# A change to a kernel

A Trainium2 kernel in raw Bass. Each change is traced through the code before it is run; then its result is given, and at the end why.

## The inputs

From the reference program:

~~~python
D_MODEL = 1024
BATCH = 1
SEQ = 512
DEPTH = 2
N_A_LAYERS = DEPTH // 2
N_B_LAYERS = DEPTH - N_A_LAYERS
CONV_WIDTH = 3
D_FF = 2816
N_HEADS = 8
QK_NOPE_DIM = 128
QK_ROPE_DIM = 64
V_HEAD_DIM = 128
Q_LORA_RANK = 512
KV_LORA_RANK = 256
ROPE_THETA = 10000.0
RMS_EPS = 1e-6
Q_BLOCK = 128
DEPTH_2 = 1
HEAD_DIM = 64
A_GROUPS = 4
A_WIDTH = A_GROUPS * HEAD_DIM
CHUNK = 128
B_HEADS = 6
B_WIDTH = B_HEADS * HEAD_DIM
DIL_PAIRS = ((128, 1), (512, 4), (2048, 16))
C_HEADS_PER_GROUP = 2
C_GROUPS = len(DIL_PAIRS)
C_HEADS = C_GROUPS * C_HEADS_PER_GROUP
C_WIDTH = C_HEADS * HEAD_DIM
C_DILATIONS = tuple(d for (w, d) in DIL_PAIRS for _ in range(C_HEADS_PER_GROUP))
N_OFFSETS = DIL_PAIRS[0][0] // DIL_PAIRS[0][1] + 1
MIX_WIDTH = A_WIDTH + B_WIDTH + C_WIDTH
IN_WIDTH = 2 * A_WIDTH + 3 * B_WIDTH + 3 * C_WIDTH
EPS = 1e-6
N_MOD = 6
_drawn_inputs = setup_inputs
def setup_inputs(seed=0):
    out = dict(first_inputs(seed))
    for name, value in second_inputs(seed + 1).items():
        if name != "x":
            out[name + "_2"] = value
    return out
def setup_inputs(seed=0):
    import zlib
    import numpy as np
    out = dict(_drawn_inputs(seed))
    spreads = {}
    factors = {'b_mix_norm': 8.0,
     'b_q_norm': 8.0,
     'kv_in_norm': 8.0,
     'kv_norm': 8.0,
     'ffn_norm': 2.939,
     'g_sgu_2': 5.374,
     'conv_b_2': 4.281,
     'b_sp_2': 2.811}
    for name, (base, spread) in spreads.items():
        noise = np.random.default_rng([zlib.crc32(name.encode()), seed]).standard_normal(out[name].shape)
        drawn = base * np.exp(spread * noise) if base else spread * noise
        out[name] = __import__('jax').numpy.asarray(drawn.astype(out[name].dtype))
    for name, factor in factors.items():
        out[name] = (out[name] * factor).astype(out[name].dtype)
    return out
~~~

## The kernel

This version passes the check below. Parts that the changes do not touch are left out, as marked.

~~~python
from contextlib import ExitStack
import numpy as np
import concourse.bass as bass
from concourse import mybir
F32 = mybir.dt.float32
F32R = mybir.dt.float32r
I32 = mybir.dt.int32
BF16 = mybir.dt.bfloat16
ACT = mybir.ActivationFunctionType
ALU = mybir.AluOpType
AX_X = mybir.AxisListType.X
P = 128
D = 1024
KD = D // P
# ... lines 15 to 25 left out
A_W, B_W, C_W = 256, 384, 384
# ... lines 27 to 33 left out
RAW = 4
# ... lines 35 to 37 left out
LINE = 4 * S
def vec_layout():
    at, out = 0, {}
    for name, n in (("a_mix", KD), ("a_conv", CONV * KD), ("b_mix", KD), ("q_norm", KQ), ("kv_in", KD),
                    ("kv_norm", KKV), ("ffn_norm0", KD), ("ffn_norm1", KD), ("ffn_conv0", CONV * 2 * FF),
                    ("ffn_conv1", CONV * 2 * FF), ("final", KD), ("b_ada", 6 * KD), ("g_mix", KD),
                    ("g_ffn", KD), ("ffn_conv2", CONV * 2 * FF), ("conv_b", 2 * FF), ("g_final", KD),
# ... lines 45 to 57 left out
PHASES = (
    ("A_CH", 16, [1]), ("A_B", 8, [1]), ("A_OUT", 8, [1]),
# ... lines 60 to 64 left out
def schedule():
    t0, m0, done_t, done_m, steps = {}, {}, [], [], 0
    for name, tiles, ends in PHASES:
        t0[name], m0[name] = len(done_t), len(done_m)
        for i in range(tiles):
            n = ends[i % len(ends)]
            for _ in range(n):
                steps += 1
                done_m.append(steps)
            steps += n == 0
# ... lines 75 to 81 stand in the diff
def build(nc, w_tiles, ada_tiles, c_in, x_in, vec_in, const_in, rope_in, mask1_in, mask2_in, gsgu_in, wsp_in, pos_in, out):
    T0, M0, DONE_T, DONE_M = schedule()
    NT = len(DONE_T)
    BY_DVE = halves(T0)
    V = vec_layout()
    C = const_layout()
    ctx = ExitStack()
    with ctx:
        def sb(name, shape, dt=F32, stack=ctx, align=32):
            return stack.enter_context(nc.sbuf_tensor(name, shape, dt, align_bytes=align))
        def sem(name):
            return ctx.enter_context(nc.semaphore(name))
        vec = sb("vec", [P, -(-V["width"] // 16) * 16])
# ... lines 95 to 99 left out
        gsgu = sb("gsgu", [P, A_W])
        nt = sb("nt", [P, 8, 4])
        X = sb("X", [P, KD, S], align=LINE)
        XH = sb("XH", [P, KD, S], F32R, align=LINE)
        XL = sb("XL", [P, KD, S], F32R, align=LINE)
        raw = sb("raw", [P, RAW, TILE])
# ... lines 106 to 109 left out
        rb = sb("rb", [P, S])
        rbl = sb("rbl", [P, S])
# ... lines 112 to 114 left out
        RAB = sb("RAB", [P, 2, S])
        RA, RB = RAB[:, 0, :], RAB[:, 1, :]
# ... lines 117 to 178 left out
        SP = sb("SP", [P, 8, S], F32, st2)
# ... lines 180 to 185 left out
        st.close()
        MB = (AT[:, 0, :], SQ[:, 0, :], AT[:, 1, :], SQ[:, 1, :])
        PB = [SQ[:, 0, :], SQ[:, 1, :], RA[:, :], RB[:, :]]
# ... lines 189 to 195 stand in the diff
        s_lov = sem("s_lov")
        s_pe = sem("s_pe")
        s_ev = sem("s_ev")
        s_ada_in = [sem(f"s_ada_in{i}") for i in range(ADA)]
# ... lines 200 to 205 stand in the diff
        s_acc2 = sem("s_acc2")
        s_ms = sem("s_ms")
        s_ssum = sem("s_ssum")
# ... lines 209 to 211 left out
        s_bc = sem("s_bc")
# ... lines 213 to 264 left out
        s_cp = sem("s_cp")
        s_crs = sem("s_crs")
        s_cn = sem("s_cn")
        s_ct = sem("s_ct")
# ... lines 269 to 274 stand in the diff
            first = V[name][0]
            return vec[:, first + i:first + i + 1] if isinstance(i, int) else vec[:, bass.ds(i + first, 1)]
        def cc(name):
            return cst[:, C[name][0]:C[name][0] + C[name][1]]
# ... lines 279 to 282 left out
        def low_done(t):
            mine = t in BY_DVE
            return (s_lov if mine else s_lo), sum((u in BY_DVE) == mine for u in range(t + 1))
        NORM_CHUNKS = [KD, KD, KD, KKV, KQ, KD, KD, KD, KD]
        N_A, N_F0, N_KV, N_LK, N_LQ, N_F1, N_FIN, N_F2, N_END = range(9)
        SQ0 = [sum(NORM_CHUNKS[:i]) for i in range(10)]
        E_A, E_F0, E_KV, E_Q, E_F1, E_M2, E_F2 = range(7)
        XL0 = [KD * e for e in range(E_M2 + 1)] + [KD * E_M2 + KD // 2]
        RB_AT = {n: i for i, n in enumerate((N_A, N_F0, N_KV, N_LK, N_F1))}
        XLP0 = {E_M2: 0, E_F2: KD // 2}
        NB_KV, NB_Q, NB_M2, NB_F2 = 0, KKV, KKV + KQ, KKV + KQ + KD
        AUX_V, AUX_2 = 0, HEADS
# ... lines 295 to 300 stand in the diff
            return bank[:, :].rearrange("p (g q) -> p g q", g=2)
        def block_a(a):
            return a // 8 * 2 + a % 2, a % 8 // 2
        STEPS_B = []
# ... lines 305 to 312 left out
        BANK_R = (5, 6)
# ... lines 314 to 351 left out
        def _(sp):
            def load(t):
                slot = t % RAW
                if t >= RAW:
                    sp.wait_ge(*low_done(t - RAW))
                sp.dma_start(raw[:, slot, :], w_tiles[t]).then_inc(s_raw[slot], 16)
            def load_ada(n, m):
                if m == 0:
                    sp.wait_ge(s_hl, FF * (n + 1))
                else:
                    sp.wait_ge(s_ada, ADA * (KD * n + m))
                for q in range(ADA):
# ... lines 364 to 373 stand in the diff
                    load_crow()
                if t == T0["UP1"] + RAW:
                    sp.wait_ge(s_ol, HEADS)
                    load_crow()
                for n in range(2):
                    down = t - T0[f"DN{n}"]
                    if down == 5:
                        load_ada(n, 0)
                    elif down >= 6 and down % 3 == 0 and down <= 3 * KD:
                        load_ada(n, down // 3 - 1)
                if t == T0["DN0"] + 3 * KD + 2:
# ... lines 385 to 392 stand in the diff
        def _(pool):
            def lo(t, k):
                if isinstance(t, int) and t in BY_DVE:
                    return
# ... lines 397 to 404 left out
            def lo_tiles(first, end):
                start = -(-first // RAW) * RAW
                for t in range(first, min(start, end)):
                    lo(t, t % RAW)
                def four(i):
                    for k in range(RAW):
                        lo(i * RAW + (start + k), k)
                rounds = max(0, (end - start) // RAW)
                repeat(pool, rounds, four, peel=rounds)
                for t in range(start + rounds * RAW, end):
                    lo(t, t % RAW)
            lo_tiles(0, T0["IN2"] + SPL)
            modulated(E_M2)
            pool.wait_ge(s_in["wsp"], 16)
            nc.gpsimd.affine_select(out=WS[:, :, :], in_=WS[:, :, :], compare_op=ALU.is_ge, fill=0.0, base=0,
                                    pattern=[[0, GROUPS], [1, P]], channel_multiplier=-1).then_inc(s_ws, 1)
# ... lines 421 to 432 stand in the diff
                slot = t % RAW
                act.wait_ge(s_raw[slot], i * (16 * per // RAW) + 16 * (t // RAW + 1))
                nc.scalar.activation(WH[t % SPL][:, :], raw[:, slot, :], ACT.Copy).then_inc(s_hi, 1)
# ... lines 436 to 444 left out
            def token_root(n, dim=D):
                act.wait_ge(s_ssum, n + 1 + (n > N_FIN))
                nc.scalar.activation(nt[:, 2, :], ps[4][:, 0:4], ACT.Sqrt, bias=epsc[:, 0:1], scale=1.0 / dim)\
                    .then_inc(s_root, 1)
            def root(n, dim, dst):
                act.wait_ge(s_ssum, n + 1)
                nc.scalar.activation(dst[:, :], ps[4][:, :], ACT.Sqrt, bias=epsc[:, 0:1], scale=1.0 / dim)\
                    .then_inc(s_root, 1)
            def residual(phase, tiles_per_m, gname, n, second=False):
                per = 4 * tiles_per_m
                def body(i):
                    for k in range(4):
                        for j in range(tiles_per_m):
                            ahead(T0[phase] + k * tiles_per_m + j, i, per)
                        m = i * 4 + k
                        act.wait_ge(s_acc, m + (SQ0[n] - 1))
                        act.wait_ge(s_ev, m + (M0[phase] + 1))
                        apart()
                        if gname:
                            nc.scalar.activation(at(XH, m), at(X, m), ACT.Copy, scale=vcol(gname, m))\
                                .then_inc(s_xh, 1)
                        nc.scalar.activation(SQ[:, k % 2, :], at(X, m), ACT.Square).then_inc(s_sq, 1)
                        if second:
                            act.wait_ge(s_acc2, m + 1)
                            apart()
                            nc.scalar.activation(AT[:, k % 2, :], at(X, m), ACT.Square, scale=vcol("final", m))\
                                .then_inc(s_sq2, 1)
                repeat(act, KD // 4, body, peel=KD // 4 if phase == PHASES[-1][0] else 0)
            def up(f, phase, bias):
                w = f"ffn_conv{f}"
                def newest_tap(M, i, dst, src, j):
                    act.wait_ge(s_ev, i * 4 + (M + 1))
                    apart()
                    nc.scalar.activation(dst[:, :], src[:, 2:S + 2], ACT.Copy, scale=vcol(w, j + 4 * FF))\
                        .then_inc(s_tap, 1)
                def hidden_hi(jj):
                    act.wait_ge(s_h, jj + (FF * f + 1))
                    apart()
                    nc.scalar.activation(at(HH, jj), CU[:, :], ACT.Copy).then_inc(s_hh, 1)
                def body(i):
                    for j in range(2):
                        t, M, jj = T0[phase] + 2 * j, M0[phase] + 2 * j, i * 2 + j
# ... lines 487 to 492 left out
                        nc.scalar.activation(CG[:, :], CG[:, :], ACT.Silu, bias=vcol("conv_b", jj) if bias else 0.0)\
# ... lines 494 to 498 left out
                    if isinstance(i, int) and f < 2:
                        act.wait_ge(s_in["c"], 16 * (f + 1))
                        nc.scalar.activation(crow, crow, ACT.Silu).then_inc(s_cact, 1)
                nc.scalar.preload_act_table(ACT.Silu)
                repeat(act, FF // 2, body, peel=1)
                hidden_hi(FF - 1)
# ... lines 505 to 512 stand in the diff
            for m in range(KD):
                if m >= 2:
                    act.wait_ge(s_acc, m - 1)
                nc.scalar.activation(SQ[:, m % 2, :], X[:, m, :], ACT.Square).then_inc(s_sq, 1)
                if m == 4:
                    ahead(T0["A_CH"])
            act.wait_ge(s_set, 1)
            def a_ch(i):
                for k in range(4):
                    if isinstance(i, int) and k == 2:
                        root(N_A, D, rb)
                    if not isinstance(i, int) or k > 0:
                        ahead(T0["A_CH"] + k, i, 4)
            repeat(act, 4, a_ch, peel=1)
            def a_b(i):
                for k in range(4):
                    ahead(T0["A_B"] + k, i, 4)
                    act.wait_ge(s_y, i * 4 + (k + 1))
                    apart()
                    nc.scalar.activation(at(MH, i * 4 + k), CU[:, :], ACT.Copy).then_inc(s_yh, 1)
            repeat(act, 2, a_b)
            residual("A_OUT", 1, "ffn_norm0", N_F0)
            root(N_F0, D, rb)
            up(0, "UP0", False)
            residual("DN0", 3, "kv_in", N_KV)
            ahead(T0["DKV"])
            root(N_KV, D, rb)
            for m in range(KD):
                nc.scalar.activation(QXH[:, m, :], X[:, m, :], ACT.Copy, scale=vcol("b_mix", m)).then_inc(s_xh, 1)
                if m % 4 == 3:
                    ahead(T0["DKV"] + 1 + m // 4)
            for k in range(KKV):
                act.wait_ge(s_ev, M0["DKV"] + k + 1)
                square(N_LK, k, k, CL[:, k, :])
            ahead(T0["DQ"])
            root(N_LK, KV_LORA, rbl)
            ahead(T0["DQ"] + 1)
            for m in range(KKV):
                act.wait_ge(s_nb, NB_KV + m + 1)
                nc.scalar.activation(CLH[:, m, :], CL[:, m, :], ACT.Copy, scale=vcol("kv_norm", m)).then_inc(s_lh, 1)
            for k in range(KQ):
                if k > 1:
                    ahead(T0["DQ"] + k)
                act.wait_ge(s_ev, M0["DQ"] + k + 1)
                square(N_LQ, k, k, QL[:, k, :])
            ahead(T0["UKV"])
            token_root(N_LQ, Q_LORA)
            def take_v(h):
                act.wait_ge(s_aux, AUX_V + h + 1)
                nc.scalar.activation(VT[:, h, :], ps[5 + (AUX_V + h) % 2][:, :], ACT.Copy).then_inc(s_auxev, 1)
            take_v(0)
            take_v(1)
            ahead(T0["UKV"] + 1)
            for k in range(2, 4):
                take_v(2 * k - 2)
                take_v(2 * k - 1)
                if k == 2:
                    for m in range(KQ):
                        act.wait_ge(s_nb, NB_Q + m + 1)
                        nc.scalar.activation(XH[:, m, :], QL[:, m, :], ACT.Copy, scale=vcol("q_norm", m))\
                            .then_inc(s_lh, 1)
                ahead(T0["UKV"] + k)
            take_v(6)
            take_v(7)
            for k in range(6):
                ahead(T0["UQ"] + k)
            def half_hi(n):
                act.wait_ge(s_pv, 4 * n + 4)
                nc.scalar.activation(pair_half(OH, n // 2, n % 2), by_head(ps[n % 2]), ACT.Copy).then_inc(s_oh, 1)
            for a in range(BLOCKS_A):
# ... lines 583 to 586 left out
                nc.scalar.activation(PB[a % 4][:, 0:L], ps[SB[a % 4]][:, 0:L], ACT.Exp,
                                     bias=stat[:, 1, a:a + 1], scale=MLA_SCALE,
                                     accum_out=stat[:, 2, a:a + 1]).then_inc(s_p, 1)
                act.wait_ge(s_rs, a + 1)
                nc.scalar.activation(PB[a % 4][:, 0:L], PB[a % 4][:, 0:L], ACT.Copy,
                                     scale=stat[:, 3, a:a + 1]).then_inc(s_pn, 1)
# ... lines 593 to 597 left out
            root(N_F1, D, rb)
            up(1, "UP1", False)
            residual("DN1", 3, None, N_FIN, second=True)
            act.dma_start(MK1[:, :, :], mask1_in).then_inc(s_in["mask"], 16)
            act.dma_start(MK2[:, :], mask2_in).then_inc(s_in["mask"], 16)
            act.dma_start(WS[:, :, :], wsp_in).then_inc(s_in["wsp"], 16)
            act.dma_start(posi[:, :], pos_in).then_inc(s_in["pos"], 16)
            act.wait_ge(s_ms, 1)
            nc.scalar.activation(nt[:, 2:4, :], nt[:, 0:2, :], ACT.Sqrt).then_inc(s_root, 1)
            def modulated(nb0, shift):
                for m in range(KD):
# ... lines 609 to 612 left out
                    else:
                        ch.link(nc.scalar.activation(MB[m % 4], MB[m % 4], ACT.Identity, bias=b))
                        nc.scalar.activation(XH[:, m, :], MB[m % 4], ACT.Copy).then_inc(s_xh, 1)
# ... lines 616 to 622 left out
            def pair_hi(c):
                act.wait_ge(s_bo, PAIR_END[c] + 1)
                nc.scalar.activation(XH[:, 2 + c, :], ps[BANK_B[c]][:, :], ACT.Copy).then_inc(s_y2h, 1)
            def stick(b):
                if b < BLOCKS_B:
# ... lines 628 to 633 left out
                    ch.link(nc.scalar.activation(E, E, ACT.Exp, scale=-1.0))
# ... lines 635 to 637 left out
                if b - 6 in PAIR_END[:-1]:
                    pair_hi(PAIR_END.index(b - 6))
            for k in range(22):
                ahead(T0["IN2"] + k)
                if k == 6:
                    act.wait_ge(s_arg, 1)
                    nc.scalar.activation(sin_t[:, :], RA[:, :], ACT.Sin, scale=vcol("sin_sign", 0)).then_inc(s_trig, 1)
# ... lines 645 to 650 left out
                if k == 9:
                    act.wait_ge(s_vs, 1)
                    nc.scalar.activation(vst[:, 1, :], vst[:, 0, :], ACT.Sqrt, bias=epsc[:, 0:1], scale=1.0 / HD)\
# ... lines 654 to 658 left out
            def class_hi(r):
                act.wait_ge(s_co, 2 * r + 2)
                nc.scalar.activation(XH[:, 5:8, r::4],
                                     ps[BANK_C[r % 2]][:, 0:3 * P].rearrange("p (c q) -> p c q", c=3),
                                     ACT.Copy).then_inc(s_y2h, 1)
# ... lines 664 to 669 left out
            def window_norm(u):
                act.wait_ge(s_crs, u + 1)
                nc.scalar.activation(PC[u % 3][:, :], PC[u % 3][:, :], ACT.Copy, scale=cstat[:, 3, u:u + 1])\
                    .then_inc(s_cn, 1)
            for b in range(BESIDE, BLOCKS_B + 4):
                stick(b)
                if b == BESIDE + 1:
                    for c in range(A_W // P):
                        act.wait_ge(s_aux, AUX_YA + c + 1)
                        nc.scalar.activation(XH[:, c, :], ps[2 + c][:, :], ACT.Copy).then_inc(s_y2h, 1)
# ... lines 680 to 691 left out
            residual("OUT2", 1, None, N_F2)
            token_root(N_F2)
            modulated(NB_F2, 3)
# ... lines 695 to 700 stand in the diff
            v = nc.vector
            v.memset(epsc[:, 0:1], EPS).then_inc(s_set, 1)
            def zero_pads():
# ... lines 704 to 727 left out
            def residual(phase, tiles_per_m, e, gname, n, gate=None, modulation=None, second=False):
                per = 4 * tiles_per_m
                def body(i):
                    for k in range(4):
                        m, M = i * 4 + k, M0[phase] + k
# ... lines 733 to 736 left out
                        if gate is None:
                            ins = v.tensor_tensor(at(X, m), bank, at(X, m), ALU.add)
                        else:
                            g = gm[:, gate, m:m + 1] if isinstance(m, int) else \
                                gm[:, gate, :][:, bass.ds(m, 1)]
                            ins = v.scalar_tensor_tensor(at(X, m), bank, g, at(X, m), ALU.mult, ALU.add)
                        ins.then_inc(s_ev, 1)
                        if gname:
                            lo_half(at(XH, m), at(XL, m), at(X, m), vcol(gname, m), (s_xh, m + (KD * e + 1)), s_xl)
                        add_square(n, m, k)
                        if second:
                            dve.wait_ge(s_sq2, m + 1)
                            dve.wait_ge(s_acc2, m + 2)
                            v.tensor_tensor(rbl[:, :], rbl[:, :], AT[:, k % 2, :], ALU.add).then_inc(s_acc2, 1)
                repeat(dve, KD // 4, body)
            def conv(dst, src, w, j, chunks, last):
                ch.link(v.tensor_scalar(dst, src[:, 2:S + 2], vcol(w, j + 2 * chunks), None, ALU.mult))
                ch.link(v.scalar_tensor_tensor(dst, src[:, 1:S + 1], vcol(w, j + chunks), dst, ALU.mult, ALU.add))
                last(v.scalar_tensor_tensor(dst, src[:, 0:S], vcol(w, j), dst, ALU.mult, ALU.add))
            def low(t, i):
                dve.wait_ge(s_hi, i * 4 + (t + 1))
                v.tensor_tensor(WL[t % SPL][:, :], raw[:, t % RAW, :], f32(WH[t % SPL][:, :]),
                                ALU.subtract).then_inc(s_lov, 1)
            def up(f, phase, deferred):
                w = f"ffn_conv{f}"
                zero_pads()
                def evict(M, i, pad):
                    product(M, i, 4)
                    if deferred:
                        ins = v.tensor_tensor(pad[:, 2:S + 2], ps[M % 4][:, :], rb[:, :], ALU.mult)
# ... lines 767 to 769 left out
                def older_taps(dst, src, j, n, last):
                    dve.wait_ge(s_tap, n)
                    ch.link(v.scalar_tensor_tensor(dst[:, :], src[:, 1:S + 1], vcol(w, j + 2 * FF), dst[:, :],
                                                   ALU.mult, ALU.add))
                    last(v.scalar_tensor_tensor(dst[:, :], src[:, 0:S], vcol(w, j), dst[:, :], ALU.mult, ALU.add))
# ... lines 775 to 777 left out
                def body(i):
                    for j in range(2):
                        t, M, jj = T0[phase] + 2 * j, M0[phase] + 2 * j, i * 2 + j
# ... lines 781 to 784 left out
                        low(t + SPL, i)
                        older_taps(CG, TG, jj, taps + 1, lambda ins: ins.then_inc(s_gc, 1))
                        evict(M + 1, i, TU)
                        low(t + 1 + SPL, i)
# ... lines 789 to 791 left out
                            ins = v.tensor_tensor(CU[:, :], CU[:, :], CG[:, :], ALU.mult)
                        else:
                            ins = v.scalar_tensor_tensor(CU[:, :], CU[:, :], vcol("conv_b", jj + FF), CG[:, :],
                                                         ALU.add, ALU.mult)
# ... lines 796 to 803 stand in the diff
                add_square(N_A, m, m)
            inverse(N_A, rb)
            def a_ch(i):
                for k in range(2):
                    for half, dst in enumerate((CG, CU)):
                        M = M0["A_CH"] + 2 * k + half
                        product(M, i, 4)
                        v.tensor_tensor(dst[:, :], ps[M % 4][:, :], rb[:, :], ALU.mult).then_inc(s_ev, 1)
# ... lines 812 to 815 left out
            def a_b(i):
                for k in range(4):
                    j, M = i * 4 + k, M0["A_B"] + k
                    product(M, i, 4)
                    v.tensor_tensor(CG[:, :], ps[M % 4][:, :], rb[:, :], ALU.mult).then_inc(s_ev, 1)
# ... lines 821 to 826 left out
            inverse(N_F0, rb)
# ... lines 828 to 830 left out
            inverse(N_KV, rb)
            def spread(dst, src):
                v.tensor_tensor(dst[:, :].rearrange("p (n q) -> p n q", n=4),
                                cc("ident").unsqueeze(1).to_broadcast([P, 4, P]),
                                src.unsqueeze(2).to_broadcast([P, 4, P]), ALU.mult).then_inc(s_dg, 1)
            def token_inverse(n):
                dve.wait_ge(s_root, n + 1)
                ch.link(v.reciprocal(nt[:, 4, :], nt[:, 2, :]))
                spread(RA, nt[:, 4, :])
# ... lines 840 to 845 left out
            def rope(M, dst, scale=1.0, by=None):
# ... lines 847 to 851 left out
                if by is not None:
                    v.tensor_tensor(RA[:, :], x[:, :], by[:, :], ALU.mult).then_inc(s_ev, 1)
                    dve.wait_ge(s_ev, M + 1)
                    x = RA
                for row in range(0, P, 32):
                    other = row ^ 32
                    ch.step(v.scalar_tensor_tensor(RB[row:row + 32, :], x[other:other + 32, :], scale,
# ... lines 859 to 861 left out
                ins = v.scalar_tensor_tensor(RA[:, :], x[:, :], scale, cos_t[:, :], ALU.mult, ALU.mult)
# ... lines 863 to 868 left out
                v.tensor_tensor(dst, RA[:, :], RB[:, :], ALU.add).then_inc(s_qk, 1)
# ... lines 870 to 873 left out
            for m in range(KD):
                lo_half(QXH[:, m, :], QXL[:, m, :], X[:, m, :], vcol("b_mix", m), (s_xh, KD * E_Q + m + 1), s_xl)
            for k in range(KKV):
                product(M0["DKV"] + k)
                v.tensor_tensor(CL[:, k, :], ps[(M0["DKV"] + k) % 4][:, :], rb[:, :], ALU.mult).then_inc(s_ev, 1)
                add_square(N_LK, k, k)
            dve.wait_ge(s_in["rope"], 32)
            rope(M0["DKV"] + KKV, KR[:, :], by=rb)
            inverse(N_LK, rbl)
            for m in range(KKV):
                v.tensor_tensor(CL[:, m, :], CL[:, m, :], rbl[:, :], ALU.mult).then_inc(s_nb, 1)
            for m in range(KKV):
                lo_half(CLH[:, m, :], CLL[:, m, :], CL[:, m, :], vcol("kv_norm", m), (s_lh, m + 1), s_ll)
            for k in range(KQ):
                product(M0["DQ"] + k)
                v.tensor_tensor(QL[:, k, :], ps[(M0["DQ"] + k) % 4][:, :], rb[:, :], ALU.mult).then_inc(s_ev, 1)
                add_square(N_LQ, k, k)
            for t in range(HEADS // 2):
                for g in range(2):
                    h, M = 2 * t + g, M0["UKV"] + 4 * t + 2 * g
# ... lines 894 to 900 left out
                if t == 1:
                    dve.wait_ge(s_bc, 1)
                    for m in range(KQ):
                        v.tensor_tensor(QL[:, m, :], QL[:, m, :], ps[4][:, :], ALU.mult).then_inc(s_nb, 1)
                if t == 2:
                    for m in range(KQ):
                        lo_half(XH[:, m, :], XL[:, m, :], QL[:, m, :], vcol("q_norm", m), (s_lh, KKV + m + 1), s_ll)
            for p in range(HEADS // 2):
                rope(M0["UQ"] + p, QR[:, p, :])
            for h in range(HEADS):
                M = M0["UQ"] + HEADS // 2 + h
                product(M)
                v.tensor_copy(QN[:, h, :], ps[M % 4][:, :]).then_inc(s_ev, 1)
            dve.wait_ge(s_in["const"], 16)
# ... lines 915 to 945 left out
            for half in range(2):
                v.memset(rbl[:, half * (S // 2):(half + 1) * (S // 2)], 0.0).then_inc(s_acc2, 1)
# ... lines 948 to 968 left out
            dve.wait_ge(s_bc, 2)
# ... lines 970 to 985 left out
            dve.wait_ge(s_bc, 3)
# ... lines 987 to 995 left out
            def positions():
                dve.wait_ge(s_in["pos"], 16)
# ... lines 998 to 1040 left out
            def v_norm():
# ... lines 1042 to 1045 left out
                dve.wait_ge(s_in["gsgu"], 16)
# ... lines 1047 to 1063 left out
            def softplus(b):
                kb = STEPS_B[b][1]
                N = S - kb * P
                sp = SP[:, b % 8, :]
# ... lines 1068 to 1070 left out
                v.scalar_tensor_tensor(sp[:, kb * P:S], ZB[b % 6][:, 0:N], 0.0, EB[b % 3][:, 0:N],
# ... lines 1072 to 1082 left out
            def stick(b):
# ... lines 1084 to 1089 left out
                if b - 7 in PAIR_END[:-1]:
                    pair_lo(PAIR_END.index(b - 7))
            for k in range(22):
# ... lines 1093 to 1101 left out
                if k == 3:
                    positions()
                    angle(RA, 0.0)
# ... lines 1105 to 1113 left out
            dve.wait_ge(s_in["mask"], 32)
# ... lines 1115 to 1166 left out
            dve.wait_ge(s_bc, 4)
            modulated(E_F2, NB_F2, 1, 3, ps[4])
            up(2, "UP2", False)
            residual("DN2", 3, None, None, N_END, gate=3)
# ... lines 1171 to 1178 stand in the diff
            def tile_ready(t, i=0, per=0):
                s, n = low_done(t)
                pe.wait_ge(s, i * per + n)
            def bank_free(M, i=0, per=0):
# ... lines 1183 to 1186 left out
            def dot(bank, t, blk, xh, xl, first, last):
                h = WH[t % SPL][:, blk * P:(blk + 1) * P]
                lo = WL[t % SPL][:, blk * P:(blk + 1) * P]
                mm(bank, h, xh, start=first, stop=False)
                mm(bank, h, xl, start=False, stop=False)
                return mm(bank, lo, xh, start=False, stop=last)
            def wide(t, M, i=0, per=0, before=None, src=(XH, XL), ready=True):
                if ready:
                    tile_ready(t, i, per)
                bank_free(M, i, per)
                for k in range(KD):
                    if before:
                        before(k)
                    last = dot(ps[M % 4][:, :], t, k, src[0][:, k, :], src[1][:, k, :], k == 0, k == KD - 1)
                last.then_inc(s_pe, 1)
            def inputs(e):
                if e < E_M2:
                    return lambda k: pe.wait_ge(s_xl, KD * e + k + 1)
                return lambda k: pe.wait_ge(s_xlp, XLP0[e] + k // 2 + 1) if k % 2 else \
                    pe.wait_ge(s_xl, XL0[e] + k // 2 + 1)
            def sum_squares(n):
                pe.wait_ge(s_acc, SQ0[n + 1])
                mm(ps[4][:, :], cc("ones"), acc[:, :], start=True, stop=True).then_inc(s_ssum, 1)
            def token_squares(src, col):
                for n in range(4):
                    last = mm(ps[4][:, col + n:col + n + 1], src[:, n * P:(n + 1) * P], cc("ones")[:, 0:1],
                              start=True, stop=True)
                last.then_inc(s_ssum, 1)
# ... lines 1215 to 1220 stand in the diff
                    wide(T0["A_CH"] + k, M0["A_CH"] + k, i, 4, inputs(E_A) if start and k == 0 else None)
                    if start and k == 2:
                        pe.wait_ge(s_in["const"], 16)
                        sum_squares(N_A)
            repeat(pe, 4, a_ch, peel=1)
            def a_b(i):
                for k in range(4):
                    wide(T0["A_B"] + k, M0["A_B"] + k, i, 4)
            repeat(pe, 2, a_b)
            def out_product(phase, src, ready):
                def body(i):
                    for k in range(4):
                        wide(T0[phase] + k, M0[phase] + k, i, 4, ready if k == 0 else None, src)
                repeat(pe, KD // 4, body)
            out_product("A_OUT", (MH, ML), lambda k: pe.wait_ge(s_yl, k + 1))
            def up(f, phase, e, n):
                def body(i):
                    start = isinstance(i, int)
                    for k in range(4):
                        if start:
                            tile_ready(T0[phase] + k)
                        else:
                            tile_ready(T0[phase] + 4 + k, i - 1, 4)
                        wide(T0[phase] + k, M0[phase] + k, i, 4, inputs(e) if start and k == 0 else None, ready=False)
# ... lines 1245 to 1247 left out
            def down(f, phase):
                def body(i):
                    for k in range(4):
                        M = M0[phase] + k
                        bank_free(M, i, 4)
                        for j in range(3):
                            t = T0[phase] + 3 * k + j
                            if isinstance(i, int):
                                tile_ready(t + 12 * i)
                            else:
                                tile_ready(t + 12, i - 1, 12)
# ... lines 1259 to 1275 left out
            for k in range(3):
                wide(T0["DKV"] + k, M0["DKV"] + k, before=inputs(E_KV) if k == 0 else None)
                if k == 0:
                    sum_squares(N_KV)
            for k in range(KQ):
                wide(T0["DQ"] + k, M0["DQ"] + k, before=inputs(E_Q) if k == 0 else None, src=(QXH, QXL))
                if k == 0:
                    sum_squares(N_LK)
            for t in range(HEADS // 2):
                tile_ready(T0["UKV"] + t)
                for j in range(4):
                    M = M0["UKV"] + 4 * t + j
                    bank_free(M)
                    for k in range(KKV):
                        if t == 0 and j == 0:
                            pe.wait_ge(s_ll, k + 1)
                        last = dot(ps[M % 4][:, :], T0["UKV"] + t, 2 * j + k, CLH[:, k, :], CLL[:, k, :],
# ... lines 1293 to 1297 left out
                    if t == 1 and j == 1:
                        spread(1, ps[4], RA)
                    if t > 0 and j % 2 == 0:
                        h = 2 * (t - 1) + j // 2
                        turn(AUX_V + h, M0["UKV"] + 2 * h + 1)
            for t in range(6):
                tile_ready(T0["UQ"] + t)
                for j in range(2):
                    M = M0["UQ"] + 2 * t + j
                    bank_free(M)
                    for k in range(KQ):
                        if t == 0 and j == 0:
                            pe.wait_ge(s_ll, KKV + k + 1)
                        last = dot(ps[M % 4][:, :], T0["UQ"] + t, KQ * j + k, XH[:, k, :], XL[:, k, :],
                                   k == 0, k == KQ - 1)
                    last.then_inc(s_pe, 1)
                    if t == 0:
                        h = HEADS - 2 + j
                        turn(AUX_V + h, M0["UKV"] + 2 * h + 1)
            pe.wait_ge(s_qk, 1 + HEADS // 2)
            pe.wait_ge(s_ev, M0["WO"])
            pe.wait_ge(s_auxev, AUX_V + HEADS)
            pe.wait_ge(s_m16, 3)
            for a in range(BLOCKS_A + 4):
                if a < BLOCKS_A and a % 2 == 0:
                    for c in (a, a + 1):
# ... lines 1324 to 1327 left out
                        mm(bank[:, 0:L], QN[:, h, qb * P:L], KN[:, h, 0:L], start=True, stop=False)
                        mm(bank[:, L - P:L], mask16[:, 0, :], mask16[:, 1, :], start=False, stop=False,
                           skip_group_check=True)
                    for c in (a, a + 1):
                        h, qb = block_a(c)
                        L, half, bank = (qb + 1) * P, h % 2 * HD, ps[SB[c % 4]]
                        mm(bank[:, 0:L], QR[half:half + HD, h // 2, qb * P:L], KR[half:half + HD, 0:L],
# ... lines 1335 to 1372 left out
            def stick(b):
                late = b < BESIDE
                if b < BLOCKS_B:
# ... lines 1376 to 1382 left out
                    mm(ps[z_bank(b)][:, 0:P], mask16[:, 0, :], mask16[:, 2, :], start=False, stop=True,
# ... lines 1384 to 1388 left out
            def suffix_sums(c):
                h, kb = STEPS_B[c]
                bank, sp, last_c = ps[BANK_R[h % 2]], SP[:, c % 8, :], before_b(c)
# ... lines 1392 to 1397 left out
                if kb < 3:
                    mm(bank[:, mid:S], cc("strict"), SP[:, last_c % 8, mid:S], start=False, stop=True,
                       skip_group_check=True)
                    mm(bank[:, mid:S], cc("tri"), sp[:, mid:S], start=False, stop=True, skip_group_check=True)
                mm(bank[:, kb * P:mid], cc("tri"), sp[:, kb * P:mid], start=True, stop=True,
                   skip_group_check=True).then_inc(s_r, 1)
            def values(c):
# ... lines 1405 to 1409 left out
                mm(ps[BANK_B[h // 2]][half:half + HD, kb * P:S], BV[:, kb, h * HD:(h + 1) * HD],
                   WT[c % 3][:, 0:S - kb * P], start=kb == 3, stop=True, skip_group_check=True)\
                    .then_inc(s_bo, 1)
            def window_logits(u):
                r, half = u // 2, u % 2 * HD
                z1, z2 = ps[BANKS_Z[u % 2][0]], ps[BANKS_Z[u % 2][1]]
                mm(z1[:, :], FT[half:half + HD, 0, r::4], FT[half:half + HD, 3, :], start=True, stop=True)
                for g in (1, 2):
                    last = mm(z2[:, (g - 1) * P:g * P], FT[half:half + HD, g, r::4],
                              FT[half:half + HD, 3 + g, r::4], start=True, stop=True)
                last.then_inc(s_cz, 1)
            def second_trip(k):
                aux, M = AUX_2 + k, M0["IN2"] + k
                if k < N_TOK:
                    turn(aux, M, strided=k in (5, 6))
            for k in range(n_in):
                wide(T0["IN2"] + k, M0["IN2"] + k, before=inputs(E_M2) if k == 0 else None)
                if k >= 1:
                    second_trip(k - 1)
                if k == 12:
                    pe.wait_ge(s_ws, 1)
                    pe.wait_ge(s_vn, 1)
                    for g in range(GROUPS):
                        last = mm(MIXED[g // 2][:, (g % 2) * 256:(g % 2) * 256 + 256]
# ... lines 1434 to 1436 left out
                if k == KEYS_AT:
                    pe.wait_ge(s_ev, M0["IN2"] + KEYS_AT)
# ... lines 1439 to 1442 left out
            pe.wait_ge(s_ev, M0["IN2"] + n_in)
# ... lines 1444 to 1461 left out
            def window_values(b):
# ... lines 1463 to 1467 left out
                for kb in range(4):
                    mm(dst[half:half + HD, 0:P], CV0[:, kb, half:half + HD], PCT[b % 2][:, kb * P:(kb + 1) * P],
                       start=kb == 0, stop=kb == 3)
                for g in (1, 2):
                    last = mm(dst[half:half + HD, g * P:(g + 1) * P],
# ... lines 1473 to 1487 left out
            spread(4, ps[4], RA)
            up(2, "UP2", E_F2, None)
            down(2, "DN2")
            pe.wait_ge(s_acc, SQ0[N_END + 1])
            token_squares(acc, 0)
            spread(5, ps[4], RA)
def constants():
    C = const_layout()
    i = np.arange(P)
    c = np.zeros((P, C["width"]), np.float32)
    def put(name, a):
        c[:, C[name][0]:C[name][0] + C[name][1]] = a
# ... lines 1500 to 1509 left out
    rope = np.stack([np.cos(ang).T[row], np.sin(ang).T[row] * sign[:, None]]).astype(np.float32)
    inv2 = (np.float32(THETA) ** (-np.arange(0, HD, 2, dtype=np.float32) / np.float32(HD))).astype(np.float32)
    mask1 = np.zeros((P, 4, S), np.float32)
# ... lines 1513 to 1519 left out
    return c, rope, mask1, mask2.astype(np.float32), inv2[row][:, None], sign[:, None]
def kernel(**inputs):
    import concourse.bacc as _bacc
    from concourse.bass_utils import run_bass_kernel_spmd as _run
    a = {k: np.asarray(v) for k, v in inputs.items()}
    const, rope, mask1, mask2, inv2, sign = constants()
# ... lines 1526 to 1528 left out
    V = vec_layout()
    parts = {
# ... lines 1531 to 1536 left out
        "conv_b": chunks(a["conv_b_2"]), "g_final": chunks(a["g_final_2"]), "b_sp": a["b_sp_2"][0].T,
        "inv_freq": inv2, "sin_sign": sign,
    }
    vec = np.ascontiguousarray(np.concatenate([parts[n] for n in V if n != "width"], axis=1))
    assert vec.shape == (P, V["width"])
    def tiles(w, cols=None):
# ... lines 1543 to 1545 left out
        if kc > BLK:
            pad = -kc % BLK
            t = np.concatenate([t, np.zeros((n, pad, P, P), t.dtype)], axis=1)
# ... lines 1549 to 1570 left out
    arrays = {
        "w_tiles": w_all, "ada_tiles": np.ascontiguousarray(a["w_ada_2"][0].T).reshape(6 * KD, P, D),
        "c_in": np.ascontiguousarray(np.broadcast_to(a["c_2"][0], (P, D))),
        "x_in": np.ascontiguousarray(a["x"][0].T.reshape(KD, P, S).transpose(1, 0, 2)),
        "vec_in": vec, "const_in": const, "rope_in": rope, "mask1_in": mask1, "mask2_in": mask2,
# ... lines 1576 to 1587 left out
~~~

## The check

Each version is built for the chip and then run in the instruction-level simulator with its race detector on. The run must end, and the outputs must be finite and agree with the reference within bounds. A version can fail by a data race, a semaphore race, a deadlock, NaN or inf, wrong values, a read of memory that it has not written, or a refusal by the build. The simulator fills memory that was never written with NaN and refuses most reads of bytes that still belong to an earlier tile.

## Change 1, to the kernel above

~~~diff
--- before.py
+++ after.py
@@ -75,7 +75,7 @@
             done_t.append(steps)
     return t0, m0, done_t, done_m
 def halves(t0):
-    own = set()
+    own = {0}
     for name in ("UP0", "UP1", "UP2"):
         own |= set(range(t0[name] + SPL, t0[name] + SPL + 2 * FF))
     return own
@@ -189,7 +189,7 @@
         SB = (4, 5, 2, 3)
         ps = [ctx.enter_context(nc.psum_tensor(f"ps{i}", [P, S], F32)) for i in range(8)]
         MIXED = (ps[7], ps[4])
-        s_in = {n: sem(f"s_in_{n}") for n in ("x0", "x1", "x2", "x3", "c", "vec", "const", "rope", "gsgu", "wsp", "mask", "pos")}
+        s_in = {n: sem(f"s_in_{n}") for n in ("x0", "x1", "x2", "x3", "x4", "x5", "x6", "x7", "c", "vec", "const", "rope", "gsgu", "wsp", "mask", "pos")}
         s_raw = [sem(f"s_raw{i}") for i in range(RAW)]
         s_hi = sem("s_hi")
         s_lo = sem("s_lo")
@@ -200,6 +200,9 @@
         s_ada = sem("s_ada")
         s_cact = sem("s_cact")
         s_set = sem("s_set")
+        s_zero = sem("s_zero")
+        s_scaled = sem("s_scaled")
+        s_rsb = sem("s_rsb")
         s_sq = sem("s_sq")
         s_acc = sem("s_acc")
         s_sq2 = sem("s_sq2")
@@ -269,6 +272,7 @@
         s_cc = sem("s_cc")
         s_co = sem("s_co")
         s_fin = sem("s_fin")
+        s_fin_pool = sem("s_fin_pool")
         s_out = sem("s_out")
         block = ctx.enter_context(nc.Block())
         def vcol(name, i):
@@ -295,6 +299,8 @@
         N_TOK = 2 * (A_W // P) + C_W // P + B_W // P
         AUX_YA = AUX_2 + N_TOK
         BLOCKS_A = 4 * HEADS
+        BY_POOL = (5, 6, 7)
+        DONE_ORDER = (0, 1, 2, 5, 3, 6, 4, 7)
         def pair_half(t, p, half):
             return t[:, 2 * p:2 * p + 2, half * 2 * P:(half + 1) * 2 * P]
         def by_head(bank):
@@ -364,10 +370,11 @@
                     sp.dma_start(ADA_SLOT[q], ada_tiles[ADA * (KD * n + m) + q]).then_inc(s_ada_in[q], 16)
             def load_crow():
                 sp.dma_start(crow, c_in).then_inc(s_in["c"], 16)
-            for k in range(RAW):
+            load(0)
+            for m in (1, 3, 5, 7):
+                sp.dma_start(X[:, m, :], x_in[:, m, :]).then_inc(s_in[f"x{m}"], 16)
+            for k in range(1, RAW):
                 load(k)
-                if k < 2:
-                    sp.dma_start(X[:, 4 * k:4 * k + 2, :], x_in[:, 4 * k:4 * k + 2, :]).then_inc(s_in[f"x{2 * k}"], 16)
             for t in range(RAW, NT):
                 load(t)
                 if t == T0["A_OUT"]:
@@ -385,8 +392,11 @@
                     sp.wait_ge(s_ada, ADA * KD)
                     for half in range(2):
                         sp.dma_start(trig[:, half, :], rope_in[half]).then_inc(s_in["rope"], 16)
-            for m in range(KD):
-                sp.wait_ge(s_fin, m + 1)
+            for m in DONE_ORDER:
+                if m in BY_POOL:
+                    sp.wait_ge(s_fin_pool, BY_POOL.index(m) + 1)
+                else:
+                    sp.wait_ge(s_fin, m + 1 - sum(p < m for p in BY_POOL))
                 sp.dma_start(out[:, m, :], X[:, m, :]).then_inc(s_out, 16)
             sp.wait_ge(s_out, 16 * KD)
         @block.gpsimd
@@ -421,12 +431,16 @@
             lo_tiles(T0["IN2"] + SPL, T0["UP2"] + SPL)
             modulated(E_F2)
             lo_tiles(T0["UP2"] + SPL, NT)
+            pool.wait_ge(s_scaled, len(BY_POOL))
+            pool.wait_ge(s_rsb, 1)
+            for m in BY_POOL:
+                nc.gpsimd.tensor_tensor(X[:, m, :], X[:, m, :], rb[:, :], ALU.mult).then_inc(s_fin_pool, 1)
         @block.scalar
         def _(act):
             ch = Chain(act, s_act)
             act.dma_start(vec[:, 0:V["width"]], vec_in).then_inc(s_in["vec"], 16)
-            for m in (1, 3):
-                act.dma_start(X[:, 2 * m:2 * m + 2, :], x_in[:, 2 * m:2 * m + 2, :]).then_inc(s_in[f"x{m}"], 16)
+            for m in (0, 2, 4, 6):
+                act.dma_start(X[:, m, :], x_in[:, m, :]).then_inc(s_in[f"x{m}"], 16)
             act.dma_start(cst[:, :], const_in).then_inc(s_in["const"], 16)
             act.dma_start(gsgu[:, :], gsgu_in).then_inc(s_in["gsgu"], 16)
             def hi(t, i=0, per=0):
@@ -505,8 +519,7 @@
             hi(0)
             act.wait_ge(s_in["vec"], 16)
             for m in range(KD):
-                if m % 2 == 0:
-                    act.wait_ge(s_in[f"x{m // 2}"], 16)
+                act.wait_ge(s_in[f"x{m}"], 16)
                 nc.scalar.activation(XH[:, m, :], X[:, m, :], ACT.Copy, scale=vcol("a_mix", m)).then_inc(s_xh, 1)
                 if m == 3:
                     hi(1)
@@ -695,6 +708,10 @@
             up(2, "UP2", True)
             residual("DN2", 3, None, N_END)
             token_root(N_END)
+            for m in BY_POOL:
+                nc.scalar.activation(X[:, m, :], X[:, m, :], ACT.Copy, scale=vcol("g_final", m)).then_inc(s_scaled, 1)
+            act.wait_ge(s_bc, 5)
+            nc.scalar.activation(rb[:, :], ps[4][:, :], ACT.Copy).then_inc(s_rsb, 1)
         @block.vector
         def _(dve):
             ch = Chain(dve, s_dve)
@@ -796,8 +813,10 @@
                         ins.then_inc(s_h, 1)
                 repeat(dve, FF // 2, body, ch, 6, peel=1)
                 hidden_lo(FF - 1)
+            v.memset(rbl[:, :], 0.0).then_inc(s_zero, 1)
             ch.link(v.memset(acc[:, :], 0.0))
             zero_pads()
+            low(0, 0)
             for m in range(KD):
                 lo_half(XH[:, m, :], XL[:, m, :], X[:, m, :], vcol("a_mix", m), (s_xh, m + 1), s_xl)
             for m in range(KD):
@@ -1171,8 +1190,9 @@
             token_inverse(N_END)
             dve.wait_ge(s_bc, 5)
             for m in range(KD):
-                v.scalar_tensor_tensor(X[:, m, :], X[:, m, :], vcol("g_final", m), ps[4][:, :], ALU.mult, ALU.mult)\
-                    .then_inc(s_fin, 1)
+                if m not in BY_POOL:
+                    v.scalar_tensor_tensor(X[:, m, :], X[:, m, :], vcol("g_final", m), ps[4][:, :], ALU.mult, ALU.mult)\
+                        .then_inc(s_fin, 1)
         @block.tensor
         def _(pe):
             mm = nc.tensor.matmul
@@ -1215,6 +1235,10 @@
             def spread(count, bank, src):
                 pe.wait_ge(s_dg, count)
                 mm(bank[:, :], cc("ones"), src[:, :], start=True, stop=True).then_inc(s_bc, 1)
+            pe.wait_ge(s_zero, 1)
+            zeros = rbl[:, :].bitcast(BF16)
+            for _ in range(14):
+                mm(ps[7][:, 0:3 * P], zeros[:, 0:P], zeros[:, 0:3 * P], start=True, stop=True)
             def a_ch(i):
                 start = isinstance(i, int)
                 for k in range(4):
~~~

### Trace

1. The hunks in order.
- `halves`: `own = {0}` puts tile 0 into `BY_DVE`. It touches every use of `low_done`, the Pool's `lo`, and `s_lo`/`s_lov`.
- `s_in`: keys x4 to x7 are added.
- New semaphores are `s_zero`, `s_scaled`, `s_rsb` and `s_fin_pool`.
- New constants are `BY_POOL = (5, 6, 7)` and `DONE_ORDER`.
- SP: tile 0 is loaded first, then X chunks 1, 3, 5, 7, then tiles 1 to 3. The output loop follows `DONE_ORDER` with two semaphores.
- Pool: a tail multiplies X[5..7] by `rb`.
- ACT: X chunks 0, 2, 4, 6 are loaded one by one, and there is a wait per chunk. A tail scales X[5..7] and copies ps[4] into `rb`.
- DVE: a memset of `rbl`, a call `low(0, 0)`, and a final loop that skips BY_POOL.
- PE: 14 matmuls of bf16 zeros into ps[7] after `s_zero`.

2. X loads. SP issues 1, 3, 5, 7 and ACT issues 0, 2, 4, 6, so each of the eight chunks is loaded once, with its own semaphore at 16. ACT waits `act.wait_ge(s_in[f"x{m}"], 16)` for every m before its XH copy. DVE's `lo_half` reads X[:, m, :] behind `(s_xh, m + 1)`, so it also follows the load. One DMA per semaphore leaves no ambiguous count.

3. Zero matmuls. `rbl` is [P, S] float32, so the bf16 bitcast has 1024 columns; slices of 128 and 384 fit. The memset precedes them by `pe.wait_ge(s_zero, 1)`. The output is 384 fp32 columns of ps[7], 1536 bytes, within one 2 KiB bank, and every matmul has start and stop. `rbl` is next written by `inverse(N_LK, rbl)` or its root, far behind PE work that follows these matmuls in order. The Trainium skill (TensorE page) states that MATMULs start and complete in program order. Nothing fails here.

4. DVE's `low(0, 0)`. It waits `s_hi >= 0*4 + 1`, and ACT's `hi(0)` is issued before its waits for the X chunks and the XH copies. It reads raw slot 0 and WH[0], writes WL[0], and raises `s_lov` to 1. On Pool, `lo(0, 0)` has an integer t in BY_DVE and returns. In `lo_tiles(0, ...)`, `start` is 0 and `peel=rounds`, so t is an integer on all rounds. Tile 0 is therefore split exactly once.

5. Counts of `low_done`. For t = 0: `mine` is true, so the pair is (s_lov, 1). For t = 1: (s_lo, 1), with tile 0 left out of the sum. For t = 4: (s_lo, 4). SP's `load(4)` uses `low_done(0)`, that is `s_lov >= 1`, met by step 4. SP's calls pass each actual tile, so those counts adapt.

6. Do callers with a loop index adapt too? `tile_ready` is
`s, n = low_done(t)` then `pe.wait_ge(s, i * per + n)`.
It assumes that tile t + i*per is split by the same engine as tile t. In A_CH the call is `wide(T0["A_CH"] + k, M0["A_CH"] + k, i, 4, ...)` with `ready` at its default True, so `tile_ready(T0["A_CH"] + k, i, 4)` runs. A_CH is the first phase, so T0["A_CH"] = 0 and it has 16 tiles.
- i = 0: k = 0 waits `s_lov >= 1`, met; k = 1, 2, 3 wait `s_lo >= 1, 2, 3`, which Pool provides.
- i = 1, k = 1: `s_lo >= 4 + 1 = 5`. Pool has done tiles 1 to 5 by then, five increments. This is right.
- i = 1, k = 0: the tile is 4, split by Pool, but the wait is on t = 0, giving `s_lov >= 1*4 + 1 = 5`.
- i = 3, k = 0: `s_lov >= 13` by the same formula.
The body comes from `repeat(pe, 4, a_ch, peel=1)`. Whether trips 1 to 3 are unrolled or dynamic, t stays 0 + k and i carries the trip.

7. Can `s_lov` reach 5 while PE waits there? `low` is the only printed increment of `s_lov`, and its printed callers are `low(0, 0)` and the bodies of `up`. The other members of BY_DVE come from `T0["UP0"] + SPL` on, so `s_lov` stands at 1 until DVE is inside `up(0, ...)`. Before that, DVE's own A_CH loop calls `product(M, i, 4)` for the banks of trip 1. The body of `product` is left out, but `v.tensor_tensor(dst[:, :], ps[M % 4][:, :], rb[:, :], ALU.mult)` consumes the product that PE makes only after the stalled wait. DVE must also pass A_B, A_OUT and `inverse(N_F0, rb)`, each fed by later PE matmuls. PE's queue is stuck at A_CH trip 1, k = 0, so these never come. The cycle is PE waiting for DVE's fifth low half, and DVE waiting for PE's fifth product.

8. Could another engine break the cycle? Pool raises `s_lo`, not `s_lov`; ACT raises `s_hi`; SP raises `s_raw`. None touches `s_lov`. Once Pool, ACT and SP run out of free slots they stall behind PE as well.

9. The final stage, briefly. DVE's `s_fin` counts 1 to 5 for m = 0 to 4, and SP waits m + 1 - 0 for those; Pool's counts 1 to 3 match `BY_POOL.index(m) + 1`. ACT scales X[5..7] behind `token_root(N_END)`, and Pool waits `s_scaled >= 3` and `s_rsb >= 1`. GpSimd touches only SBUF. One doubt remains: after `s_bc >= 5`, ACT reads ps[4] with `nc.scalar.activation(rb[:, :], ps[4][:, :], ACT.Copy)` while DVE's final loop reads ps[4], with no printed order between them. The Trainium skill (PSUM page) counts read against read by two engines on one bank and quadrant as a collision. This lies at the very end of the program, though.

10. Weighing. The stall of step 6 is certain on every schedule, and is met on the second trip of the first phase, long before the ps[4] overlap of step 9. It needs nothing from the left-out lines beyond DVE consuming PE's products in order. The forecast is a hang: PE would wait for `s_lov >= 5` when only 1 can arrive.

Verdict before the run: it deadlocks (chance of passing: 2 in 100).

### Result

The version deadlocked.

~~~text
DeadlockException: Deadlock detected!
simulate(): machine quiescent with 18 timeline(s) still parked — deadlock:
  core 0 I-11399: parked on SemWait { wait: SyncWait { sync_type: semaphore, id: 123, ant_name: Some("s_pe"), wait_mode: sem_ge_reg, wait_value: None, wait_reg: Some("Activation_tmp_1128") }, receive_overhead_ns: 4 }
  core 0 I-3293: parked on SemWait { wait: SyncWait { sync_type: semaphore, id: 123, ant_name: Some("s_pe"), wait_mode: sem_ge_reg, wait_value: None, wait_reg: Some("DVE_tmp_3290") }, receive_overhead_ns: 7 }
  core 0 I-6227: parked on SemWait { wait: SyncWait { sync_type: semaphore, id: 122, ant_name: Some("s_lov"), wait_mode: sem_ge_reg, wait_value: None, wait_reg: Some("PE_tmp_6223") }, receive_overhead_ns: 12 }
  core 0 I-734: parked on SemWait { wait: SyncWait { sync_type: semaphore, id: 120, ant_name: Some("s_hi"), wait_mode: sem_ge_imm, wait_value: Some(7), wait_reg: None }, receive_overhead_ns: 35 }
  core 0 I-73: parked on SemWait { wait: SyncWait { sync_type: semaphore, id: 121, ant_name: Some("s_lo"), wait_mode: sem_ge_imm, wait_value: Some(6), wait_reg: None }, receive_overhead_ns: 0 }
[cut]
~~~

## Trying a fix

Step 6 found this: I-6227, waiting on `s_lov` through `PE_tmp_6223`, is `tile_ready(0, i, 4)` after the peeled trip. `DVE_tmp_3290` on `s_pe` fits step 7. Later trips need counts from tile 4 + k, as PE's `up` has them; other looped phases keep one splitting engine per tile position.

~~~diff
--- before.py
+++ after.py
@@ -1243,5 +1243,9 @@
                 start = isinstance(i, int)
                 for k in range(4):
-                    wide(T0["A_CH"] + k, M0["A_CH"] + k, i, 4, inputs(E_A) if start and k == 0 else None)
+                    if start:
+                        tile_ready(T0["A_CH"] + k + 4 * i)
+                    else:
+                        tile_ready(T0["A_CH"] + 4 + k, i - 1, 4)
+                    wide(T0["A_CH"] + k, M0["A_CH"] + k, i, 4, inputs(E_A) if start and k == 0 else None, ready=False)
                     if start and k == 2:
                         pe.wait_ge(s_in["const"], 16)
~~~

Trip 0 keeps `s_lov >= 1` and `s_lo >= 1, 2, 3`; trips 1 to 3 wait for `s_lo >= 4 * i + k`, exactly the low halves Pool has made by tile 4 * i + k. Bank waits are unchanged. Remaining risks are the left-out helpers and the new tail, which the hang hid: ACT and DVE both read ps[4] there. Two reads are no data race, though a hardware collision remains possible, so passing is likely. Chance of passing: 88 in 100.

The patched version failed with a data race.

~~~text
PsumBankConflict: PSUM bank conflict (core 0): Activation READ(ps4) and the earlier DVE READ(ps4) both use PSUM bank 4, partitions 0-31, and nothing orders them: the earlier instruction is DVE instruction #1460 and engine Activation is only synchronized with DVE instructions through #1455. Two engines may not access one 2048-byte PSUM bank within the same 32-partition quadrant at the same time, reads included and whether or not their bytes overlap (here partitions 0-127 on DVE and 0-127 on Activation): the bank is one single-ported RAM per partition and the hardware does not arbitrate. On trn2 the NEFF runs to completion and NRT reports TRAINIUM_NC_ERROR_TYPE_PSUM_COLLISION (NRT_EXEC_COMPLETED_WITH_ERR, code 1004), a colliding read can return corrupted data and a colliding Activation or DVE write is mostly dropped; measured for every pairing of a PE write, an Activation read or write and a DVE read or write in one block, clean across quadrants and across banks. Order the two with a semaphore wait, or put them on different banks. (neuron-cc's scheduler fences such pairs, in a pass con
~~~

### A second try, on top of the first

The first fault is gone: PE passed the A_CH waits, and a second fault that the hang had hidden now shows, the doubt of step 9. ACT's added `nc.scalar.activation(rb[:, :], ps[4][:, :], ACT.Copy)` and DVE's final loop both read bank 4 once `s_bc` is 5. The message knows ACT to be synchronized with DVE only through #1455, while the conflicting read is #1460; no later wait joins them, and reads collide too. While both read the same bank and quadrant, one engine must finish with the bank before the other starts. ACT already raises `s_rsb` to 1 on that copy, so DVE can wait for it before its five reads. Making ACT wait for `s_fin >= 5` would also do, but would put all of Pool's multiplies behind DVE's loop and lose the split that the change wants.

~~~diff
--- before.py
+++ after.py
@@ -1190,4 +1190,5 @@
             token_inverse(N_END)
             dve.wait_ge(s_bc, 5)
+            dve.wait_ge(s_rsb, 1)
             for m in range(KD):
                 if m not in BY_POOL:
~~~

ACT's copy completes before `s_rsb` reaches 1, so all five DVE reads of ps[4] follow it. No cycle forms: ACT's copy needs only its scalings and `s_bc >= 5`, which PE raises after the `s_dg` that DVE signalled before this wait. Pool and DVE then work on different chunks of X, and Pool takes `rb` from SBUF. What remains is a fault in the output order or in values, neither of which the printed counts suggest. Chance of passing: 93 in 100.

The patched version passed the check.

The last run bears out both mends: trips past the first get their tiles, and ps[4] passes to DVE after ACT's copy. The patched version was not run on a chip. The patch cures both faults; DVE's five reads now wait for ACT's copy, and so for the three scalings before it. The first try's "other looped phases keep one splitting engine per tile position" is false: `halves` starts at `t0[name] + SPL`, so `up` and `down` change engine at their first `SPL` tile positions after trip 0 and take their counts one trip on. Its "Two reads are no data race" misjudged the check, which counts two engines' unordered reads of one bank and quadrant as a data race.

## Why change 1 failed

A wait of the form `i * per + n` holds only if one engine splits every tile of that stride. Before the change all 16 A_CH tiles were Pool's, so the count was right. By the code, a chip would hang too: no instruction that can still be reached raises s_lov to 5.

The second fault has its own rule: by the Trainium skill (PSUM page), two engines may not access one bank and quadrant at the same time, reads included. `s_bc` at 5 orders each reader after PE's write but not the readers with each other. Before the change, DVE's loop was the sole reader of that product.

The trace in hindsight. The forecast was right. Step 6 decided it, and step 7 showed that nothing raises s_lov past 1 in time. Step 7 leaned on the left-out body of `product`; the message's DVE wait on s_pe supports that point. Step 6's doubt about `repeat` is settled by the register wait: the trip is dynamic. Step 9 named a second fault, ACT and DVE both reading ps[4] after s_bc reaches 5. The deadlock stopped the first run before it, and the run after the first try reported it. In the patched version DVE waits for `s_rsb` before it reads the bank.

To carry over. When one item of a loop moves to another engine with its own semaphore, recompute each later trip's wait: a count of the form i·per + n is exact only if the semaphore that signals the item is raised per times from one trip's item to the next trip's. When a second engine starts to read a PSUM bank in a quadrant that another engine also reads, order it with the first reader as well as with the writer.
